# A change to a kernel

A Trainium2 kernel in raw Bass. Each change is traced through the code before it is run; then its result is given, and at the end why.

## The inputs

From the reference program:

~~~python
D_MODEL = 1024
BATCH = 1
SEQ = 256
DEPTH = 2
DEC_BATCH = 8
DEC_SEQ = 16
PAST_LEN = 256
CHUNK = 64
N_HEADS = 16
HEAD_DIM = D_MODEL // N_HEADS
D_FF = 2816
CONV_K = 31
N_A = DEPTH // 2
N_B = DEPTH - N_A
N_SUB = 3
ALPHA = float((2 * DEPTH) ** 0.25)
BETA = float((8 * DEPTH) ** -0.25)
Q_BLOCK = 128
LN_EPS = 1e-5
kernel_name = 'yoco_conformer_fox_stream_step'
_drawn_inputs = setup_inputs
def setup_inputs(seed: int = 0) -> dict:
    key = jax.random.key(seed)
    ks = jax.random.split(key, 40)
    n = lambda i, shape, s: jax.random.normal(ks[i], shape, jnp.float32) * s
    D = D_MODEL
    return {
        'x_prompt': n(0, (BATCH, SEQ, D), 1.0),
        'x_sample': n(1, (DEC_BATCH, DEC_SEQ, D), 1.0),
        'cache_conv': n(2, (N_A, DEC_BATCH, CONV_K - 1, D), 0.5),
        'cache_k': n(3, (DEC_BATCH, PAST_LEN, N_HEADS, HEAD_DIM), 1.0),
        'cache_v': n(4, (DEC_BATCH, PAST_LEN, N_HEADS, HEAD_DIM), BETA),
        'cache_logf': jax.nn.log_sigmoid(3.0 + n(5, (DEC_BATCH, PAST_LEN, N_HEADS), 1.0)),
        'c_prompt': n(6, (BATCH, D), 1.0),
        'c_sample': n(7, (DEC_BATCH, D), 1.0),
        'w_ada': n(8, (DEPTH, D, N_SUB * 3 * D), 0.1 * D ** -0.5),
        'b_ada': n(9, (DEPTH, N_SUB * 3 * D), 0.01),
        'ln_g': 1.0 + n(10, (DEPTH, N_SUB, D), 0.01),
        'ln_b': n(11, (DEPTH, N_SUB, D), 0.01),
        'ffn_w_gate': n(12, (DEPTH, 2, D, D_FF), D ** -0.5),
        'ffn_w_up': n(13, (DEPTH, 2, D, D_FF), D ** -0.5),
        'ffn_w_down': n(14, (DEPTH, 2, D_FF, D), BETA * D_FF ** -0.5),
        'pw1_w': n(15, (N_A, D, 2 * D), D ** -0.5),
        'pw1_b': n(16, (N_A, 2 * D), 0.01),
        'dw_w': n(17, (N_A, CONV_K, D), CONV_K ** -0.5),
        'dw_b': n(18, (N_A, D), 0.01),
        'conv_ln_g': 1.0 + n(19, (N_A, D), 0.01),
        'conv_ln_b': n(20, (N_A, D), 0.01),
        'pw2_w': n(21, (N_A, D, D), BETA * D ** -0.5),
        'pw2_b': n(22, (N_A, D), 0.01),
        'w_ada_kv': n(23, (D, 2 * D), 0.1 * D ** -0.5),
        'b_ada_kv': n(24, (2 * D,), 0.01),
        'w_k': n(25, (D, D), D ** -0.5),
        'w_v': n(26, (D, D), BETA * D ** -0.5),
        'w_f': n(27, (D, N_HEADS), D ** -0.5),
        'b_f': jnp.linspace(1.0, 6.0, N_HEADS, dtype=jnp.float32) + n(28, (N_HEADS,), 0.01),
        'w_q': n(29, (N_B, D, D), D ** -0.5),
        'w_o': n(30, (N_B, D, D), BETA * D ** -0.5),
    }
def setup_inputs(seed=0):
    import zlib
    import numpy as np
    out = dict(_drawn_inputs(seed))
    spreads = {}
    factors = {'cache_logf': 8.0,
     'b_ada': 3.721,
     'pw1_b': 5.351,
     'dw_b': 8.0,
     'conv_ln_g': 8.0,
     'conv_ln_b': 8.0,
     'pw2_b': 7.823,
     'b_ada_kv': 3.964}
    for name, (base, spread) in spreads.items():
        noise = np.random.default_rng([zlib.crc32(name.encode()), seed]).standard_normal(out[name].shape)
        drawn = base * np.exp(spread * noise) if base else spread * noise
        out[name] = __import__('jax').numpy.asarray(drawn.astype(out[name].dtype))
    for name, factor in factors.items():
        out[name] = (out[name] * factor).astype(out[name].dtype)
    return out
~~~

## The kernel

This version passes the check below. Parts that the changes do not touch are left out, as marked.

~~~python
from contextlib import ExitStack
import numpy as np
import concourse.bass as bass
from concourse import mybir
F32 = mybir.dt.float32
F32R = mybir.dt.float32r
ALU = mybir.AluOpType
ACT = mybir.ActivationFunctionType
AX = mybir.AxisListType
P = 128
D = 1024
KT = D // P
SEQ = 256
DB, DS = 8, 16
# ... lines 15 to 24 left out
NG = 1 + DB
# ... lines 26 to 28 left out
RING = 4
# ... lines 30 to 33 left out
U_FFN0 = 0
U_PW1 = U_FFN0 + FFN_UNITS
# ... lines 36 to 38 left out
U_V = U_K + KT
U_FFN2 = U_V + KT
U_Q = U_FFN2 + FFN_UNITS
U_O = U_Q + KT
U_FFN3 = U_O + KT
N_UNITS = U_FFN3 + FFN_UNITS
# ... lines 45 to 50 stand in the diff
    PAR["_end"] = (0, PAR["_end"][1] + n)
PAR["_end"] = (0, 0)
_par("ln_g", 7 * KT)
_par("ln_b", 7 * KT)
_par("cln_g", KT)
_par("cln_b", KT)
# ... lines 57 to 63 left out
PARTS = ((0, 1), (1, 1), (2, 2), (4, 2), (6, 2))
C_ID, C_ONES, C_SEL9, C_SELH, C_MP, C_MS, C_ONE = 0, 128, 256, 265, 521, 649, 665
N_CONST = 793
def build_program(nc, W, ADA, par_d, con_d, x_d, c_d, conv_d, kt_d, v_d, lf_d, wf_d,
                  y_o, kT_o, v_o, lf_o, conv_o, ncp_d, ncs_d):
    with ExitStack() as ctx:
        place = [(nc.sbuf_base + 31) // 32 * 32]
        def at(name, shape, offset, dt=F32):
            return nc.alloc_sbuf_tensor_at(name, shape, dt, offset=offset)
        def sb(name, shape, dt=F32):
            n = int(np.prod(shape[1:])) * 4
            o = place[0]
            place[0] += (n + 31) // 32 * 32
            return at(name, shape, o, dt)
        def sem(name):
            return ctx.enter_context(nc.semaphore(name))
        xa = sb("xa", [P, KT, T])
        z = sb("z", [P, KT, T])
        hH = sb("hH", [P, KT, T], F32R)
        hL = sb("hL", [P, KT, T], F32R)
# ... lines 84 to 87 left out
        hid = place[0]
        hidH = sb("hidH", [P, FT, T], F32R)
        hidL = sb("hidL", [P, FT, T], F32R)
        BLK = KT * T * 4
        land = at("land", [P, FIRST_CHUNKS, 2, 4, 256], hid)
        h32 = at("h32", [P, KT, T], hid + 3 * BLK)
        uP = at("uP", [P, KT, HIST + SEQ], hid)
        uS = at("uS", [P, KT, DB, HIST + DS], hid + KT * (HIST + SEQ) * 4)
        conv_st = at("conv_st", [P, KT, HIST * NG], hid + 2 * BLK)
# ... lines 97 to 106 left out
        hH_off = hH.manual_sbuf_range[0]
        lfS = at("lfS", [H, DB, NK], hH_off)
        lfP = at("lfP", [H, SEQ], hH_off + DB * NK * 4)
        hL_off = hL.manual_sbuf_range[0]
# ... lines 111 to 131 left out
        mods = sb("mods", [P, KT * N_VEC, NG])
# ... lines 133 to 135 left out
        Am = sb("Am", [P, 2, KT, NG])
        Bm = sb("Bm", [P, 2, KT, NG])
        Gm = sb("Gm", [P, 2, KT, NG])
# ... lines 139 to 159 left out
        assert place[0] <= nc.sbuf_usable_end, place[0] - nc.sbuf_usable_end
        ident = con[:, C_ID:C_ID + P]
        ones = con[:, C_ONES:C_ONES + P]
        bank = [ctx.enter_context(nc.psum_tensor(f"bank{i}", [P, 512], F32)) for i in range(8)]
        MEAN, VAR, ADB = bank[6], bank[4], bank[7]
        def pcol(name, c=0, n=1):
            a = PAR[name][0]
            return par[:, bass.ds(a + c, n)]
        par_in, wf_in, con_in, x_in, c_in, convc_in, lf_in, conv_out = (sem(n) for n in (
            "par_in", "wf_in", "con_in", "x_in", "c_in", "convc_in", "lf_in", "conv_out"))
        land_in = [sem(f"land_in{i}") for i in range(FIRST_CHUNKS)]
        w_in = [sem(f"w_in{i}") for i in range(RING)]
        w_hi = sem("w_hi")
        w_lo = sem("w_lo")
        w_used = sem("w_used")
        a_in = [sem(f"a_in{i}") for i in range(2)]
        a_mm, a_ev, a_tr, a_mod = (sem(n) for n in ("a_mm", "a_ev", "a_tr", "a_mod"))
        cact_ok, init_dve, init_pool = sem("cact_ok"), sem("init_dve"), sem("init_pool")
        z_ready = sem("z_ready")
        c_mm, cs_done, xc_done, xcp_done, y0_done = (sem(n) for n in (
            "c_mm", "cs_done", "xc_done", "xcp_done", "y0_done"))
        sq_done, sqs_done, ys_done, mean_ok, var_ok, msq_done = (sem(n) for n in (
            "sq_done", "sqs_done", "ys_done", "mean_ok", "var_ok", "msq_done"))
# ... lines 183 to 190 stand in the diff
        sg_done = [sem(f"sg_done{i}") for i in range(4)]
        prod = [sem(f"prod{i}") for i in range(4)]
        hidh = [sem(f"hidh{i}") for i in range(4)]
        hidl = [sem(f"hidl{i}") for i in range(4)]
        hist_ok, sig_done, u_done, tapP, tapS, convst_ok = (sem(n) for n in (
            "hist_ok", "sig_done", "u_done", "tapP", "tapS", "convst_ok"))
        diag_done, cv_mm, prod_done, pacc_done, fin1_done = (sem(n) for n in (
            "diag_done", "cv_mm", "prod_done", "pacc_done", "fin1_done"))
        silu_done = sem("silu_done")
        kf_done, vs_done, f_mm, lf_chain, lfe_done, lfg_done, ncum_done, lfo_done = (sem(n) for n in (
            "kf_done", "vs_done", "f_mm", "lf_chain", "lfe_done", "lfg_done", "ncum_done", "lfo_done"))
        kv_out, nc_out, fin_out = sem("kv_out"), sem("nc_out"), sem("fin_out")
        q_done, qp_done, qbd_done = sem("q_done"), sem("qp_done"), sem("qbd_done")
        kn_in = sem("kn_in")
        kp_in, vp_in, sk_in, sv_in = ([sem(f"{n}{i}") for i in range(2)] for n in ("kp_in", "vp_in", "sk_in", "sv_in"))
        om_done, o_mm = sem("om_done"), sem("o_mm")
        s_mm, nm_done, p_done, ri_done, pn_done, t_mm, pt_done, pv_mm, o_done = (sem(n) for n in (
            "s_mm", "nm_done", "p_done", "ri_done", "pn_done", "t_mm", "pt_done", "pv_mm", "o_done"))
        y_done = sem("y_done")
# ... lines 210 to 212 left out
        M_S0, M_S1, M_PW2, M_S2, M_KV, M_S3, M_S4, M_O, M_S5 = range(9)
        FFN_M = [M_S0, M_S2, M_S3, M_S5]
        FFN_U = [U_FFN0, U_FFN1, U_FFN2, U_FFN3]
# ... lines 216 to 232 left out
        def over_tokens(ap, k):
            return ap.unsqueeze(3).to_broadcast([P, k, DB, DS])
        block = ctx.enter_context(nc.Block())
        @block.sync
        def _(sp):
            def w_unit(n, slot, wait=True):
                if wait:
                    sp.wait_ge(w_lo, n - (RING - 1))
                sp.dma_start(raw[:, slot, :], W[n]).then_inc(w_in[slot], 16)
            def w_units(n, count, wait=True):
                for j in range(count):
                    w_unit(n + j, j % RING, wait)
            def ada_chunk(c):
                sp.wait_ge(a_mm, c)
                for j in range(2):
# ... lines 248 to 255 stand in the diff
                if na < 11:
                    with sp.Fori(na, 11) as i:
                        w_units(u + RING + RING * i, RING)
                if nd:
                    with sp.Fori(0, 2) as i:
                        for dd in range(4):
                            ada_chunk(c + na + 4 * i + dd)
                            for j in range(3):
                                w_unit(u + 48 + 12 * i + 3 * dd + j, (3 * dd + j) % RING)
                else:
                    with sp.Fori(0, 5) as i:
                        w_units(u + 48 + RING * i, RING)
# ... lines 268 to 277 stand in the diff
            sp.dma_start(conv_in[:], conv_d).then_inc(convc_in, 16)
            with sp.Fori(0, 4) as i:
                ada_chunk(CH_S1 + 2 * i)
                ada_chunk(CH_S1 + 2 * i + 1)
                w_units(U_PW1 + RING + RING * i, RING)
            w_units(U_PW2 + RING, RING)
# ... lines 284 to 287 left out
            w_units(U_K + RING, RING)
            sp.wait_ge(ncum_done, NG)
# ... lines 290 to 292 left out
            w_units(U_V, 3 * RING)
# ... lines 294 to 298 left out
            w_units(U_Q + RING, RING)
            sp.wait_ge(kv_out, 32)
            sp.wait_ge(nc_out, 48)
            sp.wait_ge(hl_done, 8 * M_S4 + 8)
            sp.wait_ge(xa_done, 5 * KT)
# ... lines 304 to 326 left out
            w_units(U_O, RING)
# ... lines 328 to 350 left out
            w_units(U_O + RING, RING)
# ... lines 352 to 358 left out
        def _(pool):
            g = nc.gpsimd
            g.memset(qbd[:], 0.0).then_inc(init_pool, 1)
            def center(n, q):
                pool.wait_ge(cs_done, n + 1)
                if q == 2:
                    pool.wait_ge(xa_done, KT * (n + (n == 0)))
                if q == 0:
                    g.tensor_tensor(z[:, 0, :], z[:, 0, :], cS[:], ALU.subtract).then_inc(y0_done, 1)
                else:
                    ks = slice(2 * q, 2 * q + 2)
                    g.tensor_tensor(xa[:, ks, :], xa[:, ks, :], cS[:].unsqueeze(1).to_broadcast([P, 2, T]),
                                    ALU.subtract).then_inc(xcp_done, 1)
            def add_tile(n, k):
                pool.wait_ge(z_ready, 2 + KT * n + k + 1)
                if k == 2:
                    g.tensor_tensor(zs[:], z[:, 1, :], z[:, 2, :], ALU.add).then_inc(ys_done, 1)
                elif k > 2:
                    pool.wait_ge(ys_done, 5 * n + k - 2)
                    g.tensor_tensor(zs[:], zs[:], z[:, k, :], ALU.add).then_inc(ys_done, 1)
            def add_square(n, k):
                pool.wait_ge(sq_done, KT * n + k + 1)
                if k == 1:
                    g.tensor_tensor(sqs[:], sqb[:, 0], sqb[:, 1], ALU.add).then_inc(sqs_done, 1)
                else:
                    pool.wait_ge(sqs_done, 6 * n + k - 1)
                    g.tensor_tensor(sqs[:], sqs[:], sqb[:, k % 2], ALU.add).then_inc(sqs_done, 1)
            def sums(n):
                for q in (0, 2, 3):
                    center(n, q)
                for k in range(1, KT - 1):
                    add_tile(n, k)
                    add_square(n, k)
# ... lines 392 to 400 stand in the diff
                        pool.wait_ge(x_in, 16)
                    dd = streams(dst[:, ks, SEQ:T])
                    g.tensor_tensor(dd, streams(z[:, ks, SEQ:T]),
                                    over_tokens(Am[:, mi % 2, ks, 1:NG], nk), ALU.mult).then_inc(hs1_done, nk)
                    pool.wait_ge(hs1_done, KT * mi + k0 + nk)
                    g.tensor_tensor(dd, dd, over_tokens(Bm[:, mi % 2, ks, 1:NG], nk), ALU.add)\
                        .then_inc(hs_done, nk)
            def residual(e):
                for k in range(KT):
                    c = e * KT + k
                    g.tensor_scalar(xa[:, k, :], z[:, k, :], gA[:, c:c + 1], bA[:, c:c + 1],
                                    ALU.mult, ALU.add).then_inc(xa_done, 1)
# ... lines 413 to 423 left out
            def add_products(d, j):
# ... lines 425 to 428 left out
                g.tensor_tensor(pacc[:, j], tprod[:, s0 % PRODS], tprod[:, (s0 + 1) % PRODS], ALU.add)\
                    .then_inc(pacc_done, 2)
                for t in range(2, TAPS_POOL):
                    pool.wait_ge(prod_done, g0 + t + 1)
                    pool.wait_ge(pacc_done, PRODS + g0 + t)
                    g.tensor_tensor(pacc[:, j], pacc[:, j], tprod[:, (s0 + t) % PRODS], ALU.add)\
# ... lines 435 to 461 left out
            pool.wait_ge(hl_done, 8 * M_KV + 8)
# ... lines 463 to 467 left out
            def pair_q(pr, s):
                for hh in range(2):
                    rows = slice(HD * hh, HD * hh + HD)
                    g.tensor_copy(qP[rows, s, hh, :], q32[rows, pr, 0:SEQ]).then_inc(qp_done, 1)
                    pool.wait_ge(qp_done, 2 * pr + hh + 1)
            def block_q(b, s):
                g.tensor_copy(knS[:, s], Kn[:, :, bass.ds(DS * b, DS)]).then_inc(qbd_done, 1)
                pool.wait_ge(qbd_done, 3 * b + 1)
                for hh in range(2):
                    rows = slice(HD * hh, HD * hh + HD)
# ... lines 478 to 502 left out
        def _(act):
            a = nc.scalar
            def refill(n, slot, wait_used=True):
                if wait_used:
                    act.wait_ge(w_used, n - (RING - 1))
                act.wait_ge(w_in[slot], landed(n, slot))
                a.activation(wH[:, slot, :], raw[:, slot, :], ACT.Copy).then_inc(w_hi, 1)
            def landed(n, slot):
                return 4 * n - 4 * slot + 16
# ... lines 512 to 519 stand in the diff
                op.then_inc(a_mod, 1)
            def shift(n):
                act.wait_ge(c_mm, n + 1)
                a.activation(cS[:], MEAN[:, 0:T], ACT.Copy, scale=float(KT)).then_inc(cs_done, 1)
            def square(n, k):
                if k == 0:
# ... lines 526 to 531 left out
            def mean_square(n, following=None):
                act.wait_ge(mean_ok, n + 1)
                a.activation(mS[:], MEAN[:, 0:T], ACT.Copy).then_inc(ms_done, 1)
                act.wait_ge(ms_done, n + 1)
                a.activation(msq[:], mS[:], ACT.Square).then_inc(msq_done, 1)
                act.wait_ge(vr_done, n + 1)
                a.activation(rstd[:], rstd[:], ACT.Sqrt, bias=eps[:, 0:1]).then_inc(sd_done, 1)
# ... lines 539 to 550 stand in the diff
                            for k in range(k0, k0 + nk):
                                a.activation(src[:, k, 0:SEQ], z[:, k, 0:SEQ], ACT.Identity,
                                             bias=Bm[:, mi % 2, k, 0:1], scale=Am[:, mi % 2, k, 0:1])\
                                    .then_inc(hp_done, 1)
# ... lines 555 to 560 stand in the diff
                    for j in range(2):
                        f, n = 2 * i + j, u + 4 * i + 2 * j
                        act.wait_ge(w_used, n + 1)
                        act.wait_ge(prod[fi], f + 1)
                        a.activation(sg[:, j, :], bank[2 * j][:, 0:T], ACT.Silu).then_inc(sg_done[fi], 1)
                        refill(n + RING, 2 * j)
                        refill(n + RING + 1, 2 * j + 1)
                        act.wait_ge(prod[fi], f + 3)
                        a.activation(hidH[:, f, :], tmp[:, j, :], ACT.Copy).then_inc(hidh[fi], 1)
                        if j == 0 and mods_of is not None:
                            ada_mods(mods_of)
                        if j == 1 and with_ada:
                            ada_evac(c + i)
                n_ln = FFN_LN[fi]
# ... lines 575 to 581 left out
                else:
                    ada_mods(c + na - 1)
                a.preload_act_table(ACT.Sqrt)
                for dd in range(KT):
                    for j in range(3):
                        m = 3 * dd + j
                        if fi < 3 or m < 20:
                            refill(u + 48 + m, m % RING)
                        if nd and j == 0:
                            ada_evac(c + na + dd)
                        if nd and j == 1:
                            ada_mods(c + na + dd)
                        if j == 1 and dd > 1:
                            square(n_ln, dd - 1)
                    if dd == 0:
                        shift(n_ln)
                    elif dd == 1:
                        square(n_ln, 0)
                square(n_ln, KT - 1)
                mean_square(n_ln, (ACT.Sigmoid, None, None, None)[fi])
            act.wait_ge(c_in, 16)
# ... lines 603 to 616 stand in the diff
            for i in range(4):
                for j in range(2):
                    d, n = 2 * i + j, U_PW1 + 4 * i + 2 * j
                    act.wait_ge(cv_mm, d + 1)
                    for t in range(TAPS_PE):
                        op = a.activation(diag[:, j, t, :], ident, ACT.Identity, scale=pcol("dw_w", CK * d + t))
                    op.then_inc(diag_done, 1)
                    ada_evac(CH_S1 + d)
                    act.wait_ge(w_used, n + 2)
                    act.wait_ge(u_done, d + 1)
                    a.activation(sg[:, j, :], bank[2 * j + 1][:, 0:T], ACT.Sigmoid,
                                 bias=pcol("pw1_b", KT + d)).then_inc(sig_done, 1)
                    refill(n + RING, 2 * j)
                    refill(n + RING + 1, 2 * j + 1)
                    act.wait_ge(u_done, 2 + d + 1)
                    if d == 2:
                        shift(1)
                    for t in range(TAPS_POOL):
                        k, slot = TAPS_PE + t, (TAPS_POOL * j + t) % PRODS
                        act.wait_ge(pacc_done, TAPS_POOL * d + t + 1)
                        w = pcol("dw_w", CK * d + k)
                        a.activation(tprod[:, slot, 0:SEQ], uP[:, d, k:k + SEQ], ACT.Identity, scale=w)
                        a.activation(tprod[:, slot, SEQ:T].rearrange("p (b t) -> p b t", b=DB),
                                     uS[:, d, :, k:k + DS], ACT.Identity, scale=w).then_inc(prod_done, 1)
                        if t == PRODS:
                            ada_mods(CH_S1 + d)
# ... lines 643 to 648 left out
            for k0, nk in PARTS:
                act.wait_ge(zn_done, KT * 1 + k0 + nk)
                for k in range(k0, k0 + nk):
                    a.activation(h32[:, k, :], z[:, k, :], ACT.Silu, bias=pcol("cln_b", k),
                                 scale=pcol("cln_g", k)).then_inc(silu_done, 1)
                act.wait_ge(silu_done, k0 + nk)
                a.activation(hH[:, k0:k0 + nk, :], h32[:, k0:k0 + nk, :], ACT.Copy).then_inc(hh_done, nk)
            def projected(u, n_ln):
                for d in range(KT):
                    refill(u + RING + d, d % RING)
                    if d == 0:
                        shift(n_ln)
# ... lines 661 to 666 left out
            split_h(M_S2, 2, h32, hH)
# ... lines 668 to 671 left out
            a.activation(lf_e[:], lf_e[:], ACT.Exp, scale=-1.0).then_inc(lfe_done, 1)
# ... lines 673 to 692 left out
            act.wait_ge(xa_done, 5 * KT)
# ... lines 694 to 715 left out
            def body(kind, i, with_ada=False, scores=True):
                for j in range(4):
                    if scores:
                        soft(kind, i, j)
                    before = earlier(kind, i, j - 2)
# ... lines 721 to 737 left out
            split_h(M_S5, 6, h32, hH)
            ffn(3)
            for k in range(KT):
                c = 6 * KT + k
                act.wait_ge(zn_done, KT * 6 + max(k + 1, 2 * (k // 2) + 2 if k > 1 else 0))
                op = a.activation(z[:, k, :], z[:, k, :], ACT.Identity, bias=pcol("ln_b", c), scale=pcol("ln_g", c))
# ... lines 744 to 746 left out
        def _(dve):
            v = nc.vector
            small = [0]
            def step(op):
                small[0] += 1
                op.then_inc(sm_done, 1)
                dve.wait_ge(sm_done, small[0])
            def refill(n, slot):
                dve.wait_ge(w_hi, n + 1)
                v.tensor_tensor(wL[:, slot, :], raw[:, slot, :], wH[:, slot, :].bitcast(F32), ALU.subtract)\
                    .then_inc(w_lo, 1)
            def center(n, k0, nk):
                dve.wait_ge(cs_done, n + 1)
                v.tensor_tensor(xa[:, k0:k0 + nk, :], xa[:, k0:k0 + nk, :],
                                cS[:].unsqueeze(1).to_broadcast([P, nk, T]), ALU.subtract).then_inc(xc_done, 1)
            def normalise(n, h=None):
                def mean_out(k0, nk):
                    ks = slice(k0, k0 + nk)
                    v.tensor_tensor(z[:, ks, :], z[:, ks, :],
                                    mS[:].unsqueeze(1).to_broadcast([P, nk, T]), ALU.subtract)\
                        .then_inc(zc_done, nk)
                def scaled(k0, nk):
                    ks = slice(k0, k0 + nk)
                    dve.wait_ge(zc_done, KT * n + k0 + nk)
                    v.tensor_tensor(z[:, ks, :], z[:, ks, :],
                                    rstd[:].unsqueeze(1).to_broadcast([P, nk, T]), ALU.mult).then_inc(zn_done, nk)
# ... lines 773 to 785 left out
                if h:
                    rest(*h, 0, 1)
                    rest(*h, 1, 1)
                mean_out(4, 2)
                scaled(4, 2)
                if h:
                    rest(*h, 2, 2)
                mean_out(6, 2)
                if h:
                    rest(*h, 4, 2)
# ... lines 796 to 801 stand in the diff
                shift, scale = mods[:, KT * vec:KT * vec + KT, :], mods[:, KT * vec + KT:KT * vec + 2 * KT, :]
                gg = pcol("ln_g", e * KT, KT).unsqueeze(2).to_broadcast([P, KT, NG])
                bb = pcol("ln_b", e * KT, KT).unsqueeze(2).to_broadcast([P, KT, NG])
                step(v.scalar_tensor_tensor(Am[:, mi % 2], scale, 1.0, gg, ALU.add, ALU.mult))
# ... lines 806 to 812 stand in the diff
            def rest(m, src, hi, lo, k0, nk):
                ks = slice(k0, k0 + nk)
                dve.wait_ge(hh_done, KT * m + k0 + nk)
                v.tensor_tensor(lo[:, ks, :], src[:, ks, :], hi[:, ks, :].bitcast(F32), ALU.subtract)\
                    .then_inc(hl_done, nk)
            def rest_h(m, src, hi, lo):
                for k0, nk in PARTS:
                    rest(m, src, hi, lo, k0, nk)
            def gate(r):
                vec = GATE_VEC[r]
                dve.wait_ge(a_mod, 4 * (vec + 1))
                v.tensor_scalar(Gm[:, r % 2], mods[:, KT * vec:KT * vec + KT, :], 1.0,
                                1.0 if r in (1, 4) else 0.5, ALU.add, ALU.mult).then_inc(gm_done, 1)
                dve.wait_ge(gm_done, r + 1)
            def add_residual(r, d, src, par2, bias=None):
# ... lines 828 to 832 left out
                if bias is None:
                    v.scalar_tensor_tensor(z[:, d, 0:SEQ], src[:, 0:SEQ], G[:, d, 0:1], xa[:, d, 0:SEQ],
                                           ALU.mult, ALU.add)
                    v.tensor_tensor(epS[:, par2].rearrange("p (b t) -> p b t", b=DB),
                                    src[:, SEQ:T].rearrange("p (b t) -> p b t", b=DB),
                                    G[:, d, 1:NG].unsqueeze(2).to_broadcast([P, DB, DS]), ALU.mult)\
                        .then_inc(ep1_done, 1)
                else:
                    v.tensor_scalar(z[:, d, 0:SEQ], src[:, 0:SEQ], bias, G[:, d, 0:1], ALU.add, ALU.mult)
                    v.scalar_tensor_tensor(epS[:, par2].rearrange("p (b t) -> p b t", b=DB),
                                           src[:, SEQ:T].rearrange("p (b t) -> p b t", b=DB), bias,
                                           G[:, d, 1:NG].unsqueeze(2).to_broadcast([P, DB, DS]),
                                           ALU.add, ALU.mult).then_inc(ep1_done, 1)
                dve.wait_ge(ep1_done, KT * r + d + 1)
                if bias is not None:
                    v.tensor_tensor(z[:, d, 0:SEQ], z[:, d, 0:SEQ], xa[:, d, 0:SEQ], ALU.add)
                v.tensor_tensor(z[:, d, SEQ:T], epS[:, par2], xa[:, d, SEQ:T], ALU.add).then_inc(z_ready, 1)
            def ffn(fi):
                u, (c, na, nd) = FFN_U[fi], FFN_ADA[fi]
                r, n_ln = FFN_SUB[fi], FFN_LN[fi]
                with dve.Fori(0, 11) as i:
                    for j in range(2):
                        f, n = 2 * i + j, u + 4 * i + 2 * j
                        dve.wait_ge(w_used, n + 2)
                        dve.wait_ge(sg_done[fi], f + 1)
                        v.tensor_tensor(tmp[:, j, :], sg[:, j, :], bank[2 * j + 1][:, 0:T], ALU.mult)\
                            .then_inc(prod[fi], 1)
                        refill(n + RING, 2 * j)
                        refill(n + RING + 1, 2 * j + 1)
                        dve.wait_ge(hidh[fi], f + 1)
                        v.tensor_tensor(hidL[:, f, :], tmp[:, j, :], hidH[:, f, :].bitcast(F32), ALU.subtract)\
                            .then_inc(hidl[fi], 1)
                gate(r)
                dve.wait_ge(xa_done, KT * (r + 1))
                for dd in range(KT):
                    for j in range(2):
                        m = 3 * dd + j
                        if fi < 3 or m < 20:
                            refill(u + 48 + m, m % RING)
# ... lines 872 to 874 left out
                    if dd == KT - 1:
                        for mi in PREP[r]:
                            prepare(mi)
# ... lines 878 to 880 left out
                    if fi < 3 or m < 20:
                        refill(u + 48 + m, m % RING)
                normalise(n_ln, NEXT_H[r])
            PREP = {0: [1], 1: [2], 2: [3, 4], 3: [5], 4: [6], 5: []}
            NEXT_H = {0: (M_S1, h32, hH, hL), 1: (M_S2, h32, hH, hL), 2: (M_KV, kv32, kvH, kvL),
                      3: (M_S4, h32, hH, hL), 4: (M_S5, h32, hH, hL), 5: None}
            dve.sem_inc(z_ready, 2)
            dve.sem_inc(u_done, 2)
            for fi in range(4):
                dve.sem_inc(prod[fi], 2)
            dve.wait_ge(par_in, 16)
            v.memset(eps[:], EPS)
# ... lines 893 to 904 stand in the diff
            dve.sem_inc(pacc_done, PRODS)
            def join(d, j):
                dve.wait_ge(cv_mm, 2 + d + 1)
                dve.wait_ge(tapP, TAPS_DVE * (d + 1))
                dve.wait_ge(tapS, TAPS_DVE * (d + 1))
                v.tensor_tensor(z[:, d, :], z[:, d, :], bank[4 + j][:, 0:T], ALU.add).then_inc(fin1_done, 1)
# ... lines 911 to 915 left out
                v.tensor_tensor(z[:, d, :], z[:, d, :], pacc[:, j], ALU.add).then_inc(z_ready, 1)
            def conv_body(i):
                for j in range(2):
# ... lines 919 to 921 left out
                    v.scalar_tensor_tensor(uP[:, d, HIST:], A[:, 0:SEQ], pcol("pw1_b", d), sg[:, j, 0:SEQ],
                                           ALU.add, ALU.mult)
                    v.scalar_tensor_tensor(uS[:, d, :, HIST:], A[:, SEQ:T].rearrange("p (b t) -> p b t", b=DB),
                                           pcol("pw1_b", d), sg[:, j, SEQ:T].rearrange("p (b t) -> p b t", b=DB),
                                           ALU.add, ALU.mult).then_inc(u_done, 1)
                    refill(n + RING, 2 * j)
                    refill(n + RING + 1, 2 * j + 1)
                    dve.wait_ge(u_done, 2 + d + 1)
                    dve.wait_ge(xa_done, KT + d + 1)
                    zP = z[:, d, 0:SEQ]
                    zS = z[:, d, SEQ:T].rearrange("p (b t) -> p b t", b=DB)
                    for t in range(TAPS_DVE):
                        k = TAPS_PE + TAPS_POOL + t
                        w = pcol("dw_w", CK * d + k)
                        sP, sS = uP[:, d, k:k + SEQ], uS[:, d, :, k:k + DS]
                        if t == 0:
                            v.tensor_scalar(zP, sP, w, pcol("dw_b", d), ALU.mult, ALU.add).then_inc(tapP, 1)
                            v.tensor_scalar(zS, sS, w, pcol("dw_b", d), ALU.mult, ALU.add).then_inc(tapS, 1)
                        else:
                            dve.wait_ge(tapP, TAPS_DVE * d + t)
                            v.scalar_tensor_tensor(zP, sP, w, zP, ALU.mult, ALU.add).then_inc(tapP, 1)
                            dve.wait_ge(tapS, TAPS_DVE * d + t)
                            v.scalar_tensor_tensor(zS, sS, w, zS, ALU.mult, ALU.add).then_inc(tapS, 1)
# ... lines 945 to 949 left out
            normalise(1, (M_PW2, h32, hH, hL))
            def projected(u, r, n_ln, with_bias):
                gate(r)
                dve.wait_ge(xa_done, KT * (r + 1))
                for d in range(KT):
                    if d == 1:
                        center(n_ln, 1, 1)
                    if d == KT - 1:
                        for mi in PREP[r]:
                            prepare(mi)
                    dve.wait_ge(w_used, u + d + 1)
                    add_residual(r, d, bank[d % RING], d % 2, bias=pcol("pw2_b", d) if with_bias else None)
                    refill(u + RING + d, d % RING)
# ... lines 963 to 971 left out
            v.scalar_tensor_tensor(lf_e[:], lf_m[:], -2.0, lf_l[:], ALU.mult, ALU.add).then_inc(lf_chain, 1)
# ... lines 973 to 977 left out
            for b in range(DB):
                v.tensor_tensor_scan(lfS[:, b, :], one_row.to_broadcast([H, NK]), lfS[:, b, :], 0.0,
                                     ALU.mult, ALU.subtract).then_inc(ncum_done, 1)
            v.tensor_tensor_scan(lfP[:], one_row.to_broadcast([H, SEQ]), lf_n[:, 0:SEQ], 0.0,
                                 ALU.mult, ALU.subtract).then_inc(ncum_done, 1)
# ... lines 983 to 1000 left out
            def norm(kind, i, j):
# ... lines 1002 to 1006 left out
                if kind == "p":
                    pr = prS[:, slot, 0:2 * w].rearrange("p (h w) -> p h w", h=2)
                    v.tensor_tensor(pr, pr, rin[:, slot, :].unsqueeze(2).to_broadcast([P, 2, w]), ALU.mult)\
                        .then_inc(pn_done, 1)
                else:
                    v.tensor_scalar(prS[:, slot, 0:w], prS[:, slot, 0:w], rin[:, slot, 0:1], None, ALU.mult)\
# ... lines 1013 to 1019 left out
            def out_stream(i, j):
                dve.wait_ge(o_mm, 4 * i + j + 1)
                for hh in range(2):
                    rows = slice(HD * hh, HD * hh + HD)
# ... lines 1024 to 1038 left out
            dve.wait_ge(xa_done, 5 * KT)
# ... lines 1040 to 1046 left out
            rest_h(M_O, z, hH, hL)
# ... lines 1048 to 1050 left out
        def _(pe):
# ... lines 1052 to 1054 left out
            def unit(n, slot, out, movH, movL, k0=0, nk=8, start=True, stop=True, ready=None):
                pe.wait_ge(w_lo, n + 1)
                for k in range(nk):
                    if ready is not None and k % 2 == 0:
                        pe.wait_ge(hl_done, KT * ready + k + 2)
                    for q, (w, m) in enumerate(((wH, movH), (wH, movL), (wL, movH))):
# ... lines 1061 to 1073 stand in the diff
                        pe.wait_ge(hl_done, KT * ready + k + 2)
                    for j in range(RING):
                        if k == 0:
                            pe.wait_ge(w_lo, n0 + j + 1)
                        three(j, k)
                pe.wait_ge(hl_done, KT * ready + KT)
                for j in range(RING):
                    three(j, KT - 2)
                    three(j, KT - 1).then_inc(w_used, 1)
            def ada_mm(c, tile, waits, bank=ADB, read=None):
                read = c if read is None else read
                if not isinstance(read, int) or read > 0:
                    pe.wait_ge(a_mod, read)
                for half in range(2):
                    waits(half)
                    for j in range(4):
                        op = mm(bank[32 * j:32 * j + 32, 0:256], cact[:, 4 * half + j, :], tile[:, half, j, :],
                                start=half == 0, stop=half == 1)
                op.then_inc(a_mm, 1)
            def ada_tr(c, bank=ADB):
                pe.wait_ge(a_ev, c + 1)
                for j in range(2):
                    op = mm(bank[:, 256 + 16 * j:256 + 16 * j + NG], adaS[:, P * j:P * j + P],
                            con[:, C_SEL9:C_SEL9 + NG], start=True, stop=True)
                op.then_inc(a_tr, 1)
            def ring_waits(c):
                return lambda half: pe.wait_ge(a_in[half], 16 * (c - FIRST_CHUNKS) + 16)
            def ada(c):
                ada_mm(c, araw, ring_waits(c))
                ada_tr(c)
            def shift(n):
                pe.wait_ge(z_ready, 2 + KT * n + 1)
                mm(MEAN[:, 0:T], ones, z[:, 0, :], start=True, stop=True).then_inc(c_mm, 1)
            def stats(n):
                pe.wait_ge(ys_done, 5 * (n + 1))
                mm(MEAN[:, 0:T], ones, zs[:], start=True, stop=False)
# ... lines 1110 to 1112 left out
                mm(MEAN[:, 0:T], ones, z[:, KT - 1, :], start=False, stop=True).then_inc(mean_ok, 1)
                pe.wait_ge(sq_done, KT * (n + 1))
                mm(VAR[:, 0:T], ones, sqb[:, 1], start=False, stop=True).then_inc(var_ok, 1)
            def ffn(fi):
                u, (c, na, nd) = FFN_U[fi], FFN_ADA[fi]
                m = FFN_M[fi]
                def gate_up(i, with_ada, turn_of=None):
                    for j in range(2):
                        f, n = 2 * i + j, u + 4 * i + 2 * j
                        pe.wait_ge(prod[fi], f + 1)
                        unit(n, 2 * j, bank[2 * j][:, 0:T], hH, hL)
                        unit(n + 1, 2 * j + 1, bank[2 * j + 1][:, 0:T], hH, hL)
                        if j == 0 and turn_of is not None:
# ... lines 1126 to 1132 stand in the diff
                if na < 11:
                    gate_up(na, False, c + na - 1)
                    with pe.Fori(na + 1, 11) as i:
                        gate_up(i, False)
                else:
                    ada_tr(c + na - 1)
                for dd in range(KT):
                    pe.wait_ge(z_ready, KT * FFN_LN[fi] + dd + 1)
                    for j, (k0, nk) in enumerate(DOWN_K):
                        n = u + 2 * FT + 3 * dd + j
                        pe.wait_ge(hidl[fi], k0 + nk)
                        unit(n, (3 * dd + j) % RING, bank[4 + dd % 2][:, 0:T], hidH, hidL, k0, nk,
                             start=j == 0, stop=j == 2)
                        if nd and j == 0:
                            ada_mm(c + na + dd, araw, ring_waits(c + na + dd))
                        if nd and j == 1:
                            ada_tr(c + na + dd)
                        if j == 0 and dd == 1:
                            shift(FFN_LN[fi])
# ... lines 1152 to 1162 stand in the diff
                pe.wait_ge(diag_done, d + 1)
                pe.wait_ge(z_ready, 2 + KT + d - 1)
                for t in range(TAPS_PE):
                    first, last = t == 0, t == TAPS_PE - 1
                    mm(bank[4 + j][:, 0:SEQ], diag[:, j, t, :], uP[:, d, t:t + SEQ], start=first, stop=last)
                for t in range(TAPS_PE):
# ... lines 1169 to 1172 left out
            def conv_body(i):
                for j in range(2):
                    d, n = 2 * i + j, U_PW1 + 4 * i + 2 * j
                    pe.wait_ge(u_done, d + 1)
                    unit(n, 2 * j, bank[2 * j][:, 0:T], hH, hL, ready=M_S1)
                    ada_mm(CH_S1 + d, araw, ring_waits(CH_S1 + d))
                    unit(n + 1, 2 * j + 1, bank[2 * j + 1][:, 0:T], hH, hL)
                    if d > 0:
                        taps(d - 1, 1 - j)
                    ada_tr(CH_S1 + d)
                    if d == 2:
                        shift(1)
# ... lines 1185 to 1189 left out
            def projected(u, n_ln, m):
                lead(u, hH, hL, m)
                for j in range(RING):
                    pe.wait_ge(z_ready, 2 + KT * n_ln + j + 1)
                    if j == 0:
                        shift(n_ln)
                    unit(u + RING + j, j, bank[j][:, 0:T], hH, hL)
# ... lines 1197 to 1200 left out
            for k in range(KT):
                if k % 2 == 0:
                    pe.wait_ge(hl_done, KT * M_KV + k + 2)
                op = mm(bank[6][0:H, 0:T], wf[:, k, :], kv32[:, k, :], start=k == 0, stop=k == KT - 1)
            op.then_inc(f_mm, 1)
            lead(U_K, kvH, kvL, M_KV)
# ... lines 1207 to 1209 left out
            for half in range(2):
                if half == 0:
                    pe.wait_ge(kf_done, KT)
                for j in range(RING):
                    n = U_V + RING * half + j
                    pe.wait_ge(w_lo, n + 1)
                    for t in range(3):
                        tok = slice(P * t, P * t + P)
                        for kk in range(2):
                            k = 2 * j + kk
                            for q, (h, w) in enumerate(((kvH, wH), (kvH, wL), (kvL, wH))):
                                op = mm(bank[3 * half + t][:, :], h[:, k, tok],
# ... lines 1222 to 1270 left out
            def values(kind, i, j):
# ... lines 1272 to 1289 left out
                else:
# ... lines 1291 to 1293 left out
                    for t in range(3):
                        rr = P if t < 2 else DS
                        for kk in range(4):
                            pair = slice(P * (4 * hf + kk), P * (4 * hf + kk) + P)
# ... lines 1298 to 1305 left out
            def body(kind, i, with_ada=False, new=True):
                for j in range(4):
# ... lines 1308 to 1316 left out
                    if with_ada and j == 2:
                        ada_mm(CH_S4 + i, araw, ring_waits(CH_S4 + i))
# ... lines 1319 to 1341 left out
        for q, (k0, nk) in enumerate(DOWN_K):
# ... lines 1343 to 1422 left out
~~~

## The check

Each version is built for the chip and then run in the instruction-level simulator with its race detector on. The run must end, and the outputs must be finite and agree with the reference within bounds. A version can fail by a data race, a semaphore race, a deadlock, NaN or inf, wrong values, a read of memory that it has not written, or a refusal by the build. The simulator fills memory that was never written with NaN and refuses most reads of bytes that still belong to an earlier tile.

## Change 1, to the kernel above

~~~diff
--- before.py
+++ after.py
@@ -45,6 +45,7 @@
 V_L0, V_KV, V_L1, N_VEC = 0, 9, 11, 20
 CHUNKS = 4 * N_VEC
 FIRST_CHUNKS = 8
+FIRST = (0, 4, 1, 5, 2, 6, 3, 7)
 PAR = {}
 def _par(name, n):
     PAR[name] = (PAR["_end"][1], n)
@@ -183,8 +184,8 @@
         ms_done, sd_done = sem("ms_done"), sem("sd_done")
         vr_done, rs_done, zc_done, zn_done, pc_done = (sem(n) for n in (
             "vr_done", "rs_done", "zc_done", "zn_done", "pc_done"))
-        ab_done, hp_done, hs1_done, hs_done, hh_done, hl_done, xa_done = (sem(n) for n in (
-            "ab_done", "hp_done", "hs1_done", "hs_done", "hh_done", "hl_done", "xa_done"))
+        ab0_done, ab_done, hp_done, hs1_done, hs_done, hh_done, hl_done, xa_done = (sem(n) for n in (
+            "ab0_done", "ab_done", "hp_done", "hs1_done", "hs_done", "hh_done", "hl_done", "xa_done"))
         sm_done = sem("sm_done")
         gm_done = sem("gm_done")
         ep1_done = sem("ep1_done")
@@ -248,8 +249,8 @@
                     sp.dma_start(araw[:, j], ADA[2 * c + j]).then_inc(a_in[j], 16)
             def ffn(fi):
                 u, (c, na, nd) = FFN_U[fi], FFN_ADA[fi]
-                if fi != 2:
-                    w_units(u, RING, wait=fi > 0)
+                if fi not in (0, 2):
+                    w_units(u, RING)
                 with sp.Fori(0, na) as i:
                     ada_chunk(c + i)
                     w_units(u + RING + RING * i, RING)
@@ -268,10 +269,12 @@
             sp.dma_start(craw[:], c_d).then_inc(c_in, 16)
             sp.dma_start(par[:], par_d).then_inc(par_in, 16)
             sp.dma_start(con[:], con_d).then_inc(con_in, 16)
-            for c in range(FIRST_CHUNKS):
-                sp.dma_start(land[:, c, 0], ADA[2 * c]).then_inc(land_in[c], 16)
-                sp.dma_start(land[:, c, 1], ADA[2 * c + 1]).then_inc(land_in[c], 16)
-            sp.dma_start(z[:], x_d).then_inc(x_in, 16)
+            for p, c in enumerate(FIRST):
+                for j in range(2):
+                    sp.dma_start(land[:, c, j], ADA[2 * c + j]).then_inc(land_in[c], 16)
+                if p == 1:
+                    sp.dma_start(z[:], x_d).then_inc(x_in, 16)
+                    w_units(U_FFN0, RING, wait=False)
             ffn(0)
             sp.dma_start(wf[:], wf_d).then_inc(wf_in, 16)
             sp.wait_ge(mean_ok, 1)
@@ -392,9 +395,12 @@
             def modulate(mi):
                 n, _, _, kv = MODS[mi]
                 dst = kv32 if mi in (3, 4) else h32
-                pool.wait_ge(ab_done, mi + 1)
+                if mi > 0:
+                    pool.wait_ge(ab_done, mi)
                 for k0, nk in PARTS:
                     ks = slice(k0, k0 + nk)
+                    if mi == 0:
+                        pool.wait_ge(ab0_done, k0 // 2 + 1)
                     if n >= 0:
                         pool.wait_ge(zn_done, KT * n + k0 + nk)
                     else:
@@ -512,8 +518,8 @@
             def ada_evac(c, bank=ADB):
                 act.wait_ge(a_mm, c + 1)
                 a.activation(adaS[:], bank[:, 0:256], ACT.Copy).then_inc(a_ev, 1)
-            def ada_mods(c, bank=ADB):
-                act.wait_ge(a_tr, c + 1)
+            def ada_mods(c, bank=ADB, place=None):
+                act.wait_ge(a_tr, (c if place is None else place) + 1)
                 for j in range(2):
                     op = a.activation(mods[:, 2 * c + j, :], bank[:, 256 + 16 * j:256 + 16 * j + NG], ACT.Identity,
                                       bias=pcol("b_ada", 2 * c + j))
@@ -539,12 +545,15 @@
                 if following is not None:
                     a.preload_act_table(following)
             def split_h(m, mi, src, dst):
-                if mi is not None:
-                    act.wait_ge(ab_done, mi + 1)
+                if mi:
+                    act.wait_ge(ab_done, mi)
                 for k0, nk in PARTS:
                     if mi is not None:
                         if mi == 0:
+                            if k0 > 0 and k0 % 2 == 0:
+                                first_mods(k0 // 2)
                             act.wait_ge(x_in, 16)
+                            act.wait_ge(ab0_done, k0 // 2 + 1)
                         elif mi != 4:
                             act.wait_ge(zn_done, KT * MODS[mi][0] + k0 + nk)
                         if mi != 4:
@@ -555,6 +564,13 @@
                         act.wait_ge(hp_done, KT * mi + k0 + nk)
                         act.wait_ge(hs_done, KT * mi + k0 + nk)
                     a.activation(dst[:, k0:k0 + nk, :], src[:, k0:k0 + nk, :], ACT.Copy).then_inc(hh_done, nk)
+                    if mi == 0 and k0 == 1:
+                        for n in range(RING):
+                            refill(n, n, wait_used=False)
+            def first_mods(pair):
+                for p in (2 * pair, 2 * pair + 1):
+                    ada_evac(p, (ADB, MEAN)[p % 2])
+                    ada_mods(FIRST[p], (ADB, MEAN)[p % 2], p)
             def ffn(fi):
                 u, (c, na, nd) = FFN_U[fi], FFN_ADA[fi]
                 def gate_up(i, with_ada, mods_of=None):
@@ -603,14 +619,8 @@
             a.activation(cact[:], craw[:], ACT.Silu).then_inc(cact_ok, 1)
             act.wait_ge(par_in, 16)
             act.wait_ge(con_in, 16)
-            for c in range(FIRST_CHUNKS):
-                ada_evac(c, (ADB, MEAN)[c % 2])
-                ada_mods(c, (ADB, MEAN)[c % 2])
-            for n in range(2):
-                refill(n, n, wait_used=False)
+            first_mods(0)
             split_h(M_S0, 0, h32, hH)
-            for n in range(2, RING):
-                refill(n, n, wait_used=False)
             ffn(0)
             split_h(M_S1, 1, h32, hH)
             act.wait_ge(hl_done, 8 * M_S1 + 8)
@@ -796,6 +806,15 @@
                 scaled(6, 2)
                 if h:
                     rest(*h, 6, 2)
+            def prepare_first(pair):
+                dve.wait_ge(a_mod, 4 * pair + 4)
+                ks = slice(2 * pair, 2 * pair + 2)
+                shift, scale = mods[:, 2 * pair:2 * pair + 2, :], mods[:, KT + 2 * pair:KT + 2 * pair + 2, :]
+                gg = pcol("ln_g", 2 * pair, 2).unsqueeze(2).to_broadcast([P, 2, NG])
+                bb = pcol("ln_b", 2 * pair, 2).unsqueeze(2).to_broadcast([P, 2, NG])
+                step(v.scalar_tensor_tensor(Am[:, 0, ks], scale, 1.0, gg, ALU.add, ALU.mult))
+                step(v.scalar_tensor_tensor(Bm[:, 0, ks], scale, 1.0, bb, ALU.add, ALU.mult))
+                v.tensor_tensor(Bm[:, 0, ks], Bm[:, 0, ks], shift, ALU.add).then_inc(ab0_done, 1)
             def prepare(mi):
                 _, e, vec, _ = MODS[mi]
                 dve.wait_ge(a_mod, 4 * (vec + 2))
@@ -806,7 +825,7 @@
                 step(v.scalar_tensor_tensor(Bm[:, mi % 2], scale, 1.0, bb, ALU.add, ALU.mult))
                 v.tensor_tensor(Bm[:, mi % 2], Bm[:, mi % 2], shift, ALU.add).then_inc(ab_done, 1)
             def modulate(mi):
-                dve.wait_ge(ab_done, mi + 1)
+                dve.wait_ge(ab_done, mi)
                 for k in range(KT):
                     v.tensor_scalar(kv32[:, k, 0:SEQ], z[:, k, 0:SEQ], Am[:, mi % 2, k, 0:1],
                                     Bm[:, mi % 2, k, 0:1], ALU.mult, ALU.add).then_inc(hp_done, 1)
@@ -893,12 +912,14 @@
             g0, b0 = PAR["ln_g"][0], PAR["ln_b"][0]
             v.tensor_scalar(gA[:], par[:, g0:g0 + 7 * KT], ALPHA, None, ALU.mult)
             v.tensor_scalar(bA[:], par[:, b0:b0 + 7 * KT], ALPHA, None, ALU.mult).then_inc(init_dve, 1)
-            prepare(0)
-            for n in range(2):
-                refill(n, n)
-            rest_h(M_S0, h32, hH, hL)
-            for n in range(2, RING):
-                refill(n, n)
+            for pair in range(KT // 2):
+                prepare_first(pair)
+                for k0, nk in PARTS:
+                    if k0 // 2 == pair:
+                        rest(M_S0, h32, hH, hL, k0, nk)
+                if pair == 0:
+                    for n in range(RING):
+                        refill(n, n)
             ffn(0)
             dve.wait_ge(hist_ok, 2)
             dve.sem_inc(cv_mm, 2)
@@ -1061,13 +1082,15 @@
                         op = mm(out, tile_w(w, slot, k), m[:, k0 + k, :],
                                 start=start and k == 0 and q == 0, stop=stop and k == nk - 1 and q == 2)
                 op.then_inc(w_used, 1)
-            def lead(n0, movH, movL, ready):
+            def lead(n0, movH, movL, ready, before={}):
                 def three(j, k):
                     for q, (w, m) in enumerate(((wH, movH), (wH, movL), (wL, movH))):
                         op = mm(bank[j][:, 0:T], tile_w(w, j, k), m[:, k, :],
                                 start=k == 0 and q == 0, stop=k == KT - 1 and q == 2)
                     return op
                 for k in range(KT - 2):
+                    if k in before:
+                        before[k]()
                     if k < 2:
                         pe.wait_ge(hl_done, KT * ready + k + 1)
                     elif k % 2 == 0:
@@ -1126,7 +1149,8 @@
                             ada_tr(turn_of)
                         if j == 1 and with_ada:
                             ada_mm(c + i, araw, ring_waits(c + i))
-                lead(u, hH, hL, m)
+                lead(u, hH, hL, m, {0: first_two_pairs, 2: lambda: first_pair(2),
+                                    4: lambda: first_pair(3)} if fi == 0 else {})
                 ada_mm(c, araw, ring_waits(c))
                 with pe.Fori(1, na) as i:
                     gate_up(i, True, c + i - 1)
@@ -1152,11 +1176,16 @@
                 stats(FFN_LN[fi])
             pe.wait_ge(con_in, 16)
             pe.wait_ge(cact_ok, 1)
-            for c in range(FIRST_CHUNKS + 1):
-                if c < FIRST_CHUNKS:
-                    ada_mm(c, land[:, c], lambda half, c=c: pe.wait_ge(land_in[c], 32), (ADB, MEAN)[c % 2], c - 1)
-                if c > 0:
-                    ada_tr(c - 1, (ADB, MEAN)[(c - 1) % 2])
+            def first_pair(pair):
+                for p in (2 * pair, 2 * pair + 1):
+                    c = FIRST[p]
+                    ada_mm(p, land[:, c], lambda half, c=c: pe.wait_ge(land_in[c], 32), (ADB, MEAN)[p % 2], p - 1)
+                    if p % 2:
+                        ada_tr(p - 1, (ADB, MEAN)[(p - 1) % 2])
+                ada_tr(p, (ADB, MEAN)[p % 2])
+            def first_two_pairs():
+                first_pair(0)
+                first_pair(1)
             ffn(0)
             def taps(d, j):
                 pe.wait_ge(u_done, 2 + d + 1)
~~~

### Trace

1. Hunks in diff order.
 - Constants: `FIRST = (0, 4, 1, 5, 2, 6, 3, 7)`.
 - Semaphores: `ab0_done` is added.
 - Sync: FFN0's first four units move from `ffn(0)` into the first-chunk loop; `land` loads follow `FIRST`; `z` loads after position 1.
 - Pool `modulate`: `ab_done >= mi` for mi > 0, else `ab0_done >= k0 // 2 + 1`.
 - Scalar `ada_mods`: a `place` argument, so the wait is on `a_tr >= place + 1`.
 - Scalar `split_h`: calls `first_mods(k0 // 2)` at k0 = 2, 4, 6, waits on `ab0_done`, and refills four units after k0 = 1.
 - Scalar start: the loop over eight chunks becomes `first_mods(0)`.
 - Vector: `prepare_first(pair)` is added on `a_mod`, `Am[:, 0, ks]`, `Bm[:, 0, ks]`; `modulate` waits `ab_done >= mi`; the start interleaves pairs, rests and refills.
 - PE: `lead` takes `before`; the first chunks run inside it as `first_pair`, in banks 7 (`ADB`) and 6 (`MEAN`).

2. Chunk to vector mapping. Chunk c writes `mods[:, 2 * c + j, :]`. Pair 0 holds chunks 0 and 4, so mods 0, 1 and 8, 9. `prepare_first(0)` reads shift `mods[0:2]` and scale `mods[8:10]`. Pair 3 holds chunks 3 and 7: mods 6, 7 and 14, 15, read as `[6:8]` and `[14:16]`. Addresses agree.

3. How many `a_mod` increments does a chunk give? In `ada_mods`, `op.then_inc(a_mod, 1)` stands at the indentation of `for j`, so only the last activation increments: one per chunk. The old code agrees: `prepare(0)` waited `4 * (vec + 2)` = 8 after eight chunks, and `ada_mm` waits `a_mod >= read` with read = c - 1. The printed initial increments on Vector cover `z_ready`, `u_done` and `prod`, not `a_mod`.

4. Scalar, first trip. `first_mods(0)` runs p = 0 and 1: `ada_evac(0)` needs `a_mm >= 1`, `ada_mods(0, .., 0)` needs `a_tr >= 1`; then `a_mm >= 2`, `a_tr >= 2`. Afterwards `a_mod` = 2. `split_h(M_S0, 0, ..)` begins with k0 = 0: the test `k0 > 0 and k0 % 2 == 0` is false, so no further chunk is taken. Then `act.wait_ge(x_in, 16)` and `act.wait_ge(ab0_done, 1)`.

5. Vector, first trip. Does anything give `ab0_done` = 1 by then? `prepare_first(0)` starts with `dve.wait_ge(a_mod, 4 * pair + 4)`, that is `a_mod >= 4`. Values for pairs 0 to 3 are 4, 8, 12, 16. After pair's own two chunks the count is 2, 4, 6, 8. Vector therefore waits at 2 for 4.

6. Can another instruction raise `a_mod` to 4? The next `ada_mods` on Scalar is in `first_mods(1)`, at k0 = 2, behind the wait on `ab0_done >= 1` in the same instruction stream. `ada_mods` is the only printed incrementer, and all its callers are on Scalar. The circle is: Scalar waits `ab0_done` from Vector; Vector waits `a_mod` from Scalar's later code. No timing of DMA or PE opens it.

7. PE at that time. `first_two_pairs` runs at k = 0 of `lead`. p = 0: `ada_mm(0)`, read = -1, no wait. p = 1: read = 0, no wait; `ada_tr(0)` on `a_ev >= 1`; `ada_tr(1)` on `a_ev >= 2`. p = 2: `a_mod >= 1`, met. p = 3: `a_mod >= 2`, met; then `ada_tr(2)` waits `a_ev >= 3`, which needs `ada_evac(2)` in `first_mods(1)`. PE stops too. Pool stops at `ab0_done >= 1`.

8. Does the last pair matter as well? `prepare_first(3)` wants 16, while the eight first chunks give only 8. The next increments come from Scalar's `ffn(0)`, behind `split_h`, whose k0 = 6 trip needs `ab0_done >= 4`. So even an unseen start value of 2 would leave pair 1 wanting 8 with 6 given.

9. Is there a failure before the stop? PSUM: p = 2 rewrites bank 7 only after `a_mod >= 1`, when Scalar has read chunk 0's columns 256 and up; p = 3 rewrites bank 6 after `a_mod >= 2`. The Trainium skill's PSUM page asks for guarding by bank and quadrant; these waits do that, since `ada_evac` precedes `ada_mods` and the latter's completion carries the count. While Scalar copies chunk 0 from bank 7, p = 1 writes bank 6. For `ada_tr(0)` into bank 7, `a_ev >= 1` says that copy is complete. `adaS` is overwritten by `ada_evac(1)` only after `a_tr >= 1`.

10. Does h32 overwrite land? `land` chunks are 8192 bytes each; `h32` begins at 3 * 12288 = 36864, so it covers the upper half of chunk 4 and all of chunk 5 (40960 to 49152). Tiles 0 and 1 end at 39936, inside chunk 4, which pair 0 has consumed. In this run `h32` is never written, as its writers sit behind `ab0_done`.

11. DMA moves. `raw` slots 0 to 3 are first filled with `w_in[slot]` at 16, and `landed(n, n)` = 4n - 4n + 16 = 16. Each `land_in[c]` takes two DMAs and is awaited at the full 32. `z` is awaited at `x_in >= 16`. Nothing there fails. The names `first_pair` and `first_two_pairs` are defined before PE's `ffn(0)` is called, so the closure resolves. The new Vector operands are `[P, 2, NG]` SBUF slices, with both factors of equal shape, and each `step` waits before the next dependent operation.

12. Weighing. The certain fault is the threshold `4 * pair + 4` against two increments per pair: 4 is wanted, 2 can exist, and Scalar cannot pass `ab0_done >= 1` to make more. It is met at the first modulation on every schedule. No earlier race or illegal operand was found. The forecast is that the kernel hangs, with Scalar, Vector, Pool and PE all waiting.

Verdict before the run: it deadlocks (chance of passing: 2 in 100).

### Result

The version deadlocked.

~~~text
DeadlockException: Deadlock detected!
simulate(): machine quiescent with 34 timeline(s) still parked — deadlock:
  core 0 I-13287: parked on SemWait { wait: SyncWait { sync_type: semaphore, id: 125, ant_name: Some("a_mm"), wait_mode: sem_ge_reg, wait_value: None, wait_reg: Some("SP_tmp_153") }, receive_overhead_ns: 0 }
  core 0 I-1416: parked on SemWait { wait: SyncWait { sync_type: semaphore, id: 151, ant_name: Some("ab0_done"), wait_mode: sem_ge_imm, wait_value: Some(1), wait_reg: None }, receive_overhead_ns: 8 }
  core 0 I-2390: parked on SemWait { wait: SyncWait { sync_type: semaphore, id: 151, ant_name: Some("ab0_done"), wait_mode: sem_ge_imm, wait_value: Some(1), wait_reg: None }, receive_overhead_ns: 8 }
  core 0 I-4916: parked on SemWait { wait: SyncWait { sync_type: semaphore, id: 128, ant_name: Some("a_mod"), wait_mode: sem_ge_imm, wait_value: Some(4), wait_reg: None }, receive_overhead_ns: 7 }
[cut]
~~~

## Trying a fix

Step 5 found this fault. The a_mod wait for 4 is Vector's in prepare_first(0); the two ab0_done waits for 1 fit Scalar and Pool, stopped behind it. A pair supplies two counts, so the threshold must be 2 * pair + 2; only this line has the slip.

~~~diff
--- before.py
+++ after.py
@@ -808,5 +808,5 @@
                     rest(*h, 6, 2)
             def prepare_first(pair):
-                dve.wait_ge(a_mod, 4 * pair + 4)
+                dve.wait_ge(a_mod, 2 * pair + 2)
                 ks = slice(2 * pair, 2 * pair + 2)
                 shift, scale = mods[:, 2 * pair:2 * pair + 2, :], mods[:, KT + 2 * pair:KT + 2 * pair + 2, :]
~~~

The thresholds become 2, 4, 6 and 8, exactly what FIRST supplies after each pair, so Scalar's next first_mods no longer depends on itself. The code that never ran is the risk: h32 over land chunks 4 and 5, banks 6 and 7 inside lead, and left-out lines. Chunk 5 is consumed before pair 1 reaches into it, and PE's a_mod waits stay behind. A pass is likely. Chance of passing: 88 in 100.

The patched version passed the check.

The run confirms that the waits for 2, 4, 6 and 8 can be met and that no second fault was hidden, in the simulator only; the patched version was not run on a chip. The patch cures the fault: Vector still waits for both of a pair's chunks, and no order is added. It gives up nothing of the change, and the printed code shows no other place to mend. The forecast named the left-out lines as a risk.

## Why change 1 failed

The rule comes from the code: a threshold must be reachable from increments that do not themselves depend on the wait. The old `prepare(0)` waited for 8, and Scalar handled all eight chunks before its own first wait on `ab_done`, so that threshold could be met. A chip would hang too, since the code's semaphore counts close the circle whatever the timing; not run there.

The trace in hindsight. The forecast was right, and steps 3 to 6 decided it. The result settles the doubt in step 8 about an unseen start value of `a_mod`: the wait for 4 stayed parked. The patched version's pass supports, in the simulator only, what steps 9 to 11 conclude on banks, the `land` overlap and the moved loads. Some side points rest on left-out lines, such as `T` = 384 behind step 10's byte counts, and Pool's call of `modulate(0)` in step 7. Neither of these decides the verdict.

To carry over. When a batch of producers is split into smaller groups interleaved with their consumers, recount each semaphore threshold from the increments per item, and check that none of the needed increments sits behind a wait that the consumer can meet only after it has passed this threshold. A wait on the consumer's earlier groups is fine: in the patched version the counts of pair 1 sit behind `ab0_done >= 1`, which Vector gives before it waits for them.
